# A change to a kernel

A Trainium2 kernel in Tile. Each change is traced through the code before it is run; then its result is given, and at the end why.

## The inputs

From the reference program:

~~~python
D_MODEL = 1024
BATCH = 1
SEQ = 256
DEPTH = 1
GRID_W = 64
CTX_LEN = 256
ATTN_WIDTH = 512
N_HEADS = 8
N_KV_HEADS = 2
HEAD_DIM = ATTN_WIDTH // N_HEADS
KV_REP = N_HEADS // N_KV_HEADS
KV_WIDTH = N_KV_HEADS * HEAD_DIM
CONV_WIDTH = D_MODEL - ATTN_WIDTH
CONV_HEADS = 8
CONV_K = 3
MIX_WIDTH = ATTN_WIDTH + CONV_WIDTH
IN_COLS = ATTN_WIDTH + 2 * KV_WIDTH + 3 * CONV_WIDTH
ROPE_THETA = 10000.0
ROPE_AXIS_DIM = HEAD_DIM // 2
ROPE_FREQS = ROPE_AXIS_DIM // 2
Q_BLOCK = 128
N_GROUPS = 4
EXPERTS_PER_GROUP = 8
N_EXPERTS = N_GROUPS * EXPERTS_PER_GROUP
TOP_K = 2
D_EXPERT = 768
MOE_BLOCK = 128
N_MOD = 6
EPS = 1e-6
CHUNK = 64
D_FF = 2816
FFN_RES_WEIGHT = 0.5
ADA_SUBLAYERS = 3
ADA_WIDTH = ADA_SUBLAYERS * 3 * D_MODEL
MLA_HEADS = 8
MLA_Q_RANK = 256
MLA_KV_RANK = 128
MLA_NOPE = 64
MLA_ROPE = 32
MLA_V = 64
CA_HEADS = 8
CA_HEAD_DIM = 64
CA_LEFT_CHUNKS = 8
CA_BAND = CA_LEFT_CHUNKS + 1
MAX_REL_DIST = 256
CA_WIDTH = CA_HEADS * CA_HEAD_DIM
NEG_INF = -1e30
def setup_inputs(seed=0):
    out = dict(first_inputs(seed))
    for name, value in second_inputs(seed + 1).items():
        if name != "x":
            out[name + "_2"] = value
    return out
def setup_inputs(seed=0):
    import zlib
    import numpy as np
    out = dict(_drawn_inputs(seed))
    spreads = {}
    factors = {'norm1_g': 4.949,
     'q_norm_g': 8.0,
     'k_norm_g': 8.0,
     'attn_out_g': 6.32,
     'conv_out_g': 8.0,
     'norm2_g': 4.715,
     'final_g': 2.836,
     'mla_q_norm_2': 8.0,
     'mla_kv_norm_2': 2.829,
     'rel_bias_2': 4.384,
     'ffn2_norm_2': 3.848}
    for name, (base, spread) in spreads.items():
        noise = np.random.default_rng([zlib.crc32(name.encode()), seed]).standard_normal(out[name].shape)
        drawn = base * np.exp(spread * noise) if base else spread * noise
        out[name] = __import__('jax').numpy.asarray(drawn.astype(out[name].dtype))
    for name, factor in factors.items():
        out[name] = (out[name] * factor).astype(out[name].dtype)
    return out
~~~

## The kernel

This version passes the check below. Parts that the changes do not touch are left out, as marked.

~~~python
import math
from contextlib import ExitStack
import numpy as np
import concourse.bass as bass
import concourse.tile as tile
from concourse import mybir
from concourse.bass import ds
from concourse._compat import with_exitstack
F32 = mybir.dt.float32
F32R = mybir.dt.float32r
I32 = mybir.dt.int32
AF = mybir.ActivationFunctionType
OP = mybir.AluOpType
AX = mybir.AxisListType
PSUM = bass.MemoryType.PSUM
DRAM = bass.MemoryType.DRAM
P = 128
D = 1024
KD = D // P
T = 256
# ... lines 21 to 59 left out
    I = inputs
# ... lines 61 to 89 left out
def tile_kernel(ctx: ExitStack, tc: tile.TileContext, A: dict, out: bass.AP):
    nc = tc.nc
    SB = dict(reuse_waits="tile")
    psum = {}
    def cut(**tags):
# ... lines 95 to 99 left out
        psum["pool"] = psum["stack"].enter_context(
            tc.tile_pool(name="psum_" + "_".join(tags), bufs=1, space=PSUM, **SB))
# ... lines 102 to 106 left out
    def mm_bank(name="mm"):
# ... lines 108 to 111 left out
    def split(hi, lo, src, eng=None):
        nc.scalar.copy(hi, src)
        (eng or nc.vector).tensor_tensor(lo, src, hi.bitcast(F32), op=OP.subtract)
# ... lines 115 to 118 left out
    keep = ctx.enter_context(tc.tile_pool(name="keep", bufs=1))
    small = ctx.enter_context(tc.tile_pool(name="small", bufs=2))
# ... lines 121 to 134 left out
    ones = keep.tile([P, P], F32, name="ones")
    nc.gpsimd.memset(ones, 1.0)
# ... lines 137 to 139 left out
    X = keep.tile([P, 2, D], F32, name="X")
# ... lines 141 to 146 left out
    def wide(shape, tag, name=None):
        return wides["pool"].tile(shape, F32, tag=tag, bufs=dict(tmp=2, dg=4, full=2, sq=4)[tag], name=name or tag)
    def load_part(pool, W, part):
        raws = []
        for q in range(2):
# ... lines 152 to 154 left out
            raws.append(raw)
        return raws
# ... lines 157 to 160 left out
    def gemv_steps(raws, sT, bias=None, R=None):
        ps = mm_bank("gv")
        if R is None:
            R = wide([P, 512], "tmp", "R")
        if bias is not None:
            r, row = bias
            for j in range(4):
                nc.tensor.matmul(ps[32 * j:32 * j + 32, :256], ones[r:r + 1, 0:32], row[:, 256 * j:256 * j + 256],
                                 start=True, stop=False, tile_position=(r, 32 * j))
        for k in range(KD):
            for j in range(4):
                nc.tensor.matmul(ps[32 * j:32 * j + 32, :256], sT[:, k, :],
                                 raws[k // 4][:, k % 4, 256 * j:256 * j + 256],
                                 start=(bias is None and k == 0), stop=(k == KD - 1), tile_position=(0, 32 * j))
# ... lines 175 to 177 left out
    def all_sums(acc):
        ps = mm_bank("gv")
        R = wide([P, 512], "tmp", "R")
        for j in range(4):
            nc.tensor.matmul(ps[32 * j:32 * j + 32, :256], ones[:, 0:32], acc[:, 256 * j:256 * j + 256],
                             start=True, stop=True, tile_position=(0, 32 * j))
# ... lines 184 to 192 left out
    def gemv_mod(R, dst, b, g=None, col=0):
        nc.vector.tensor_tensor(jh(dst), gemv_cols(R)[:, :, col:col + 97:32], jh(b), op=OP.add)
        if g is not None:
            nc.vector.scalar_tensor_tensor(dst, dst, 1.0, g, op0=OP.add, op1=OP.mult)
    def gemv_modp(R, dst, b, g=None):
        R, m = R[:, 0:256], R[:, 256:512]
        qk = lambda a: a.rearrange("p (q k) -> p q k", k=KD)
        nc.vector.tensor_tensor(qk(m), qk(R), ka("dsel")[:, :, None].to_broadcast([P, 32, KD]), op=OP.mult)
        nc.vector.tensor_reduce(dst, m.rearrange("p (q k) -> p k q", k=KD), axis=AX.X, op=OP.add)
        nc.vector.tensor_tensor(dst, dst, b, op=OP.add)
        if g is not None:
# ... lines 204 to 207 left out
    def row_sums_steps(raws, s, acc, brow=None):
        nc.scalar.activation(acc, raws[0][:, 0], AF.Copy, scale=s[:, 0:1])
        if brow is not None:
            r, row = brow
            nc.vector.tensor_tensor(acc[r:r + 1], acc[r:r + 1], row, op=OP.add)
        for k in range(1, KD):
            nc.vector.scalar_tensor_tensor(acc, raws[k // 4][:, k % 4], s[:, k:k + 1], acc, op0=OP.mult, op1=OP.add)
# ... lines 215 to 220 left out
    def sum_bcast_steps(acc):
        for n in range(2):
            ns = slice(512 * n, 512 * n + 512)
            ps = mm_bank("bc")
            nc.tensor.matmul(ps, ones, acc[:, ns], start=True, stop=True)
            nc.scalar.copy(acc[:, ns], ps)
            yield n
    def keep_warm(n, src, bank=acc_bank):
        ps = bank("warm")
        for i in range(n):
            nc.tensor.matmul(ps[:, 0:src.shape[-1]], ident, src, start=True, stop=True)
    dry = small.tile([P, 1], F32, name="dry", bufs=1)
    junk = small.tile([P, 512], mybir.dt.bfloat16, name="junk", bufs=1)
    def sumsq(dst, src):
        nc.scalar.activation(junk[:, 0:src.shape[-1]], src, AF.Square, accum_out=dst)
    def diag(r):
        dg = wide([P, P], "dg")
        nc.vector.tensor_scalar(dg, ident, r, None, op0=OP.mult)
        return dg
    def row_rstd(x, r=None):
        s2 = small.tile([P, 2], F32, tag="s2", bufs=4, name="s2")
        if r is None:
            r = small.tile([P, 1], F32, tag="rs", bufs=4, name="rs")
        sumsq(s2[:, 0:1], x[:, 0:512])
        nc.vector.tensor_scalar(s2[:, 0:1], s2[:, 0:1], 1.0 / D, EPS, op0=OP.mult, op1=OP.add)
        sumsq(s2[:, 1:2], x[:, 512:1024])
        nc.scalar.activation(r, s2[:, 1:2], AF.Sqrt, bias=s2[:, 0:1], scale=1.0 / D)
        nc.vector.reciprocal(r, r)
        return r
    def scale_split(hi, lo, src, sc, sh, pool_lo=False):
        full = wide([P, T], "full")
        nc.scalar.activation(hi, src, AF.Identity, bias=sh, scale=sc)
        nc.vector.tensor_scalar(full, src, sc, sh, op0=OP.mult, op1=OP.add)
        (nc.gpsimd if pool_lo else nc.vector).tensor_tensor(lo, full, hi.bitcast(F32), op=OP.subtract)
    def norm_banks(*tags):
        return [bank(tag, "xT") for tag in tags]
    def norm_T(banks, x, t, n, s2=None):
        if s2 is not None:
            sumsq(s2[:, t, n:n + 1], x[:, t, 512 * n:512 * n + 512])
        for k in range(4 * n, 4 * n + 4):
            o = (k % 2) * T + t * P
            nc.tensor.transpose(banks[k // 2][:, o:o + P], x[:, t, k * P:(k + 1) * P], ident)
    def rstd(r, s2, t):
        nc.vector.tensor_scalar(s2[:, t, 0:1], s2[:, t, 0:1], 1.0 / D, EPS, op0=OP.mult, op1=OP.add)
# ... lines 265 to 271 stand in the diff
        fulls = []
        for k in range(KD + 1):
            if k < KD:
                full = wide([P, T], "full")
                o = (k % 2) * T
                nc.vector.scalar_tensor_tensor(full, banks[k // 2][:, o:o + T], scol[:, k:k + 1], rbs,
                                               op0=OP.mult, op1=OP.mult)
                nc.scalar.activation(hi[:, k], full, AF.Identity, bias=bcol[:, k:k + 1])
                fulls.append(full)
            if k:
                j = k - 1
                nc.vector.scalar_tensor_tensor(lo[:, j], fulls[j], bcol[:, j:j + 1], hi[:, j].bitcast(F32),
                                               op0=OP.add, op1=OP.subtract)
    g_keep = ctx.enter_context(tc.tile_pool(name="g_keep", bufs=1, **SB))
    GT2 = g_keep.tile([P, D], F32, name="GT2")
    GS2 = g_keep.tile([P, D], F32, name="GS2")
    SH2 = g_keep.tile([P, D], F32, name="SH2")
    G1 = g_keep.tile([P, D], F32, name="G1")
    R5 = GT2[:, 768:1024]
    gs2p = g_keep.tile([P, KD], F32, name="gs2p")
    sh2p = g_keep.tile([P, KD], F32, name="sh2p")
    rs = g_keep.tile([P, 2], F32, name="rs")
    open_wide()
    st_ak = ExitStack()
    ak = st_ak.enter_context(tc.tile_pool(name="ak", bufs=1, **SB))
    wgr = ak.tile([P, KD, 36], F32, name="wgr")
    Lc = ak.tile([P, 36], F32, name="Lc")
    def ka(name):
        o, n = _COLS[name]
        return KA[:, o - N_KEEP:o - N_KEEP + n]
    GT1 = G1
    R4 = GS2[:, 0:512]
# ... lines 304 to 308 left out
    KA = ak.tile([P, CONST.shape[1] - N_KEEP], F32, name="KA")
# ... lines 310 to 313 left out
    vtok = GT2[:, T:T + 512].rearrange("p (a d) -> p a d", a=4)
    rinv = GT2[:, 0:T]
# ... lines 316 to 321 left out
    nc.sync.dma_start(X, A["x"][0].rearrange("(t p) d -> p t d", p=P))
# ... lines 323 to 329 left out
    nc.vector.tensor_copy(sT2, sc2_[:, :, None].to_broadcast([P, KD, 32]))
    for i in range(2):
        nc.vector.tensor_copy(sT1[:, :, 16 * i:16 * i + 16], S24[:, 8 * i:8 * i + 8, None].to_broadcast([P, 8, 16]))
    big = a1.tile([P, 16, T], F32, name="big")
    xT = big.rearrange("p (k s) t -> p k s t", s=2)
    for s_, src in ((0, C), (1, X)):
        dg = [diag(row_rstd(src[:, t])) for t in range(2)]
        for k in range(0, KD, 2):
            ps = mm_bank("xT")
            for kk in range(2):
                for t in range(2):
                    nc.tensor.matmul(ps[:, kk * T + t * P:kk * T + (t + 1) * P],
                                     src[:, t, (k + kk) * P:(k + kk + 1) * P], dg[t], start=True, stop=True)
            nc.scalar.copy(xT[:, k:k + 2, s_], ps.rearrange("p (k t) -> p k t", k=2))
    cols = a1.tile([P, 2, 2, KD], F32, name="cols")
    for part in range(2):
        R = gemv(parts.pop(part), sT1)
        v = gemv_cols(R)
        keep_warm((28, 14)[part], R[:, 0:P], mm_bank)
# ... lines 349 to 374 left out
    def head_stats(tiles, pool):
        ps = mm_bank("hs")
        for i, sq in enumerate(tiles):
            nc.tensor.matmul(ps[32 * i:32 * i + 32, :T], ka("ind"), sq, start=True, stop=True,
                             tile_position=(0, 32 * i))
# ... lines 380 to 383 left out
    def head_bcast(i, n):
        ps = mm_bank("hb")
        nc.tensor.matmul(ps[:, :T], ka(f"bsel{i}")[0:32 * n], rinv[0:32 * n], start=True, stop=True)
        return ps[:, :T]
    def square(src, eng=None):
        sq = wide([P, T], "sq")
        if eng is None:
# ... lines 391 to 394 left out
    def rope(dst, src, cos, sin, pool):
        ps = mm_bank("sw")
# ... lines 397 to 409 left out
    for i, h in ((0, hx), (1, hc)):
        kvs = [mm_bank("kv") for s_ in range(2)]
# ... lines 412 to 423 left out
    def q_tile(i):
        ps = mm_bank("q")
# ... lines 426 to 430 left out
    def q_stack(i, src):
        for half in range(2):
            nat, oth = slice(64 * half, 64 * half + 64), slice(64 - 64 * half, 128 - 64 * half)
            nc.scalar.copy(qs_[nat, 4 * half + i], src[nat])
            nc.vector.tensor_tensor(qs_[oth, 4 * half + i], src[nat], qs_[nat, 4 * half + i].bitcast(F32),
                                    op=OP.subtract)
# ... lines 437 to 439 left out
    def k_stack(c, src):
        cs = slice(c * T, (c + 1) * T)
        for half in range(2):
            nat, oth = slice(64 * half, 64 * half + 64), slice(64 - 64 * half, 128 - 64 * half)
            nc.scalar.copy(khh[nat, half, cs], src[nat])
            nc.scalar.copy(khh[oth, half, cs], src[nat])
            nc.vector.tensor_tensor(klz[nat, half, cs], src[nat], khh[nat, half, cs].bitcast(F32), op=OP.subtract)
    for half in range(2):
        oth = slice(64 - 64 * half, 128 - 64 * half)
        nc.vector.tensor_scalar(klz[oth, half], ones[oth, 0:1].to_broadcast([64, 512]), 0.0, None, op0=OP.mult)
# ... lines 450 to 476 left out
    for g in (1, 2, 0):
        raw = raw_g.pop(g)
        for i in range(4):
# ... lines 480 to 483 left out
            ps = mm_bank("g")
# ... lines 485 to 522 left out
    def load_wo(q, n):
        ns = slice(n * 512, (n + 1) * 512)
# ... lines 525 to 552 left out
    cut(S=3, o=1, tp=2, mm=2)
    st_at = ExitStack()
    at = st_at.enter_context(tc.tile_pool(name="at", bufs=1, **SB))
    sqs, pes, PTs = [], [], []
    def scores(i, t, half):
        S = bank("S", "S")
# ... lines 559 to 563 left out
        nc.vector.tensor_reduce(nm[:, 0:1], S, axis=AX.X, op=OP.max, negate=True)
        nc.vector.tensor_tensor(nm[:, 0:1], nm[:, 0:1], r, op=OP.mult)
        pe = at.tile([P, 512], F32, tag="pe", bufs=4, name="pe")
        nc.scalar.activation(pe, S, AF.Exp, bias=nm[:, 0:1], scale=r, accum_out=nm[:, 1:2])
# ... lines 568 to 586 left out
    ws = KA[:, oc:oc + KD * 36].rearrange("p (k n) -> p k n", k=KD)
# ... lines 588 to 590 left out
    def meanwhile():
        yield from merge_steps(cv, 4, "conv_out_g", cv_sq)
        for n in range(2):
            ps = mm_bank("g1")
# ... lines 595 to 599 left out
        nc.vector.tensor_tensor(ws, wgr, sh2c[:, :, None].to_broadcast([P, KD, 36]), op=OP.mult)
        gemv_mod(R4, gs2c, gcol("b_mod4"), gcol("norm2_g"))
        gemv_modp(R4, gs2p, gcol("b_mod4p"), gcol("norm2_gp"))
        nc.vector.tensor_tensor(wgr, wgr, gs2c[:, :, None].to_broadcast([P, KD, 36]), op=OP.mult)
        yield
        rows = row_sums_steps(parts.pop(6), sc2_, SH2)
        for k in gemv_steps(parts.pop(5), sT1, brow(3), R5):
            if k is not None:
                next(rows, None)
            yield
        ps = mm_bank("lc")
        for k in range(KD):
            nc.tensor.matmul(ps[:, 0:36], ones, ws[:, k], start=(k == 0), stop=(k == KD - 1))
# ... lines 613 to 616 left out
    more = meanwhile()
# ... lines 618 to 630 left out
    def add_acc(t, n, acc, gate, scale=1.0, eng=nc.vector):
        ns = slice(n * 512, (n + 1) * 512)
        tmp = wide([P, 512], "tmp")
        nc.vector.scalar_tensor_tensor(tmp, acc, scale, gate[:, ns], op0=OP.mult, op1=OP.mult)
        eng.tensor_tensor(X[:, t, ns], X[:, t, ns], tmp, op=OP.add)
# ... lines 636 to 638 left out
    def logits(n):
        if n == 0:
            Lp.extend((mm_bank("Lp"), bank("o", "Lp")))
        for t in range(2):
            sumsq(s2[:, n, t:t + 1], X[:, t, 512 * n:512 * n + 512])
        for t in range(2):
            ps = tp_bank("xT2")
            for kk in range(4):
                k = 4 * n + kk
                nc.tensor.transpose(ps[:, kk * P:(kk + 1) * P], X[:, t, k * P:(k + 1) * P], ident)
# ... lines 649 to 657 left out
    for n in range(2):
        ns = slice(n * 512, (n + 1) * 512)
        accs = [bank("S", f"wo{t}") for t in range(2)]
        ws = []
        for a, k in enumerate(order):
# ... lines 663 to 665 left out
            ws.append((a, k, wh, wl))
            if a != 6:
                for t in range(2):
                    ts = slice(t * P, (t + 1) * P)
                    for b, kk, wh, wl in ws:
                        mm3(accs[t], mhi[:, kk, ts], mlo[:, kk, ts], wh, wl, b == 0, b == 7)
                ws = []
            if n == 1 and a == 2:
                logits(0)
            elif n == 1 and a == 5:
                logits_mm(0)
                nc.scalar.activation(dry, X[:, 1, 0:1], AF.Sqrt, bias=eps, scale=0.0)
# ... lines 678 to 715 left out
    B = tabs.tile([P, 8, T], F32, name="B")
    COS = tabs.tile([P, T], F32, name="COS")
    SIN = tabs.tile([P, T], F32, name="SIN")
    m_keep = st_e.enter_context(tc.tile_pool(name="m_keep", bufs=1, **SB))
    slot = m_keep.tile([P, 2, 32], F32, name="slot")
    Wt = m_keep.tile([P, 2, 32], F32, name="Wt")
# ... lines 722 to 725 left out
    me = st_e.enter_context(tc.tile_pool(name="me", bufs=2, **SB))
# ... lines 727 to 734 left out
    keep_warm(12, X[:, 1, 0:P], mm_bank)
# ... lines 736 to 738 left out
    V.tensor_reduce(m1g[:, :, :, None], ge(Le), axis=AX.X, op=OP.max)
    V.tensor_reduce(gmax, Lg, axis=AX.X, op=OP.max)
    V.tensor_tensor(ge(eq), ge(Le), m1g[:, :, :, None].to_broadcast([P, 2, 4, 8]), op=OP.is_equal)
    V.tensor_tensor(eg, Lg, gmax.to_broadcast([P, 2, 4]), op=OP.is_equal)
    V.tensor_tensor(ge(eq), ge(eq), rev[:, None, None, 24:32].to_broadcast([P, 2, 4, 8]), op=OP.mult)
    V.tensor_tensor(eg, eg, rev[:, None, 0:4].to_broadcast([P, 2, 4]), op=OP.mult)
    V.tensor_reduce(vm[:, :, :, None], ge(eq), axis=AX.X, op=OP.max)
    V.tensor_reduce(vg, eg, axis=AX.X, op=OP.max)
    V.tensor_tensor(ge(A1), ge(eq), vm[:, :, :, None].to_broadcast([P, 2, 4, 8]), op=OP.is_equal)
    V.tensor_tensor(ne, eg, vg.to_broadcast([P, 2, 4]), op=OP.not_equal)
    other = ne[:, :, :, None].to_broadcast([P, 2, 4, 8])
    V.scalar_tensor_tensor(ge(Lm), other, NEG, ge(Le), op0=OP.mult, op1=OP.add)
    V.scalar_tensor_tensor(L2, A1, 2 * NEG, Lm, op0=OP.mult, op1=OP.add)
    V.tensor_reduce(m2, L2, axis=AX.X, op=OP.max)
    for t in range(2):
        V.scalar_tensor_tensor(eq[:, t], L2[:, t], m2[:, t], rev, op0=OP.is_equal, op1=OP.mult)
    V.tensor_reduce(v2, eq, axis=AX.X, op=OP.max)
# ... lines 756 to 758 left out
    rk = mm_bank("rk")
    nc.tensor.matmul(rk[:, 0:32], kc("tri"), A12[:, 0], start=True, stop=True)
    nc.tensor.matmul(rk[:, 32:64], kc("tri"), A12[:, 1], start=True, stop=False)
    nc.tensor.matmul(rk[:, 32:64], ones, A12[:, 0], start=False, stop=True)
    V.scalar_tensor_tensor(slot, A12, -1000.0, rk[:, 0:64].rearrange("p (t e) -> p t e", t=2), op0=OP.mult, op1=OP.add)
    def weights():
        for t in range(2):
            nc.tensor.matmul(rk[:, 64:96], ones, A12[:, t], start=(t == 0), stop=(t == 1))
        e4, gw, m1, e2, w1, W2, cm = (st(n) for n in (4, 1, 1, 1, 1, 32, 1))
        V.tensor_tensor(e4, Lg, gmax.to_broadcast([P, 2, 4]), op=OP.subtract)
        nc.scalar.activation(e4, e4, AF.Exp)
        V.tensor_reduce(m1, Lm, axis=AX.X, op=OP.max)
        V.tensor_tensor(e2, m2, m1, op=OP.subtract)
        nc.scalar.activation(e2, e2, AF.Exp)
        V.tensor_reduce(gw, e4, axis=AX.X, op=OP.add)
        V.reciprocal(gw, gw)
        V.tensor_scalar(w1, e2, 1.0, None, op0=OP.add)
        V.reciprocal(w1, w1)
        V.tensor_tensor(w1, w1, gw, op=OP.mult)
        V.tensor_tensor(e2, e2, w1, op=OP.mult)
        V.tensor_tensor(A12, A12, A1m, op=OP.subtract)
        V.tensor_tensor(Wt, A1m, w1.to_broadcast([P, 2, 32]), op=OP.mult)
        V.tensor_tensor(W2, A12, e2.to_broadcast([P, 2, 32]), op=OP.mult)
        V.tensor_tensor(Wt, Wt, W2, op=OP.add)
        cm = cm[:, 0]
        V.tensor_reduce(cm, rk[:, 64:96], axis=AX.X, op=OP.max)
        V.tensor_scalar(cm, cm, -16.5, 1.0 / 32, op0=OP.add, op1=OP.mult)
        V.tensor_copy(nblk, cm)
    FG = SH2
    yas = [GS2, G1]
    macc = [[acc_bank(f"macc{t}{n}") for n in range(2)] for t in range(2)]
    Xp = X.rearrange("p t (q k) -> p t k q", k=KD)
    def prep(g):
        oh = me.tile([P, 2, 4, 32], F32, name="oh")
        ohr = me.tile([P, 2, 4, 32], F32, name="ohr", bufs=1)
        for t in range(2):
            nc.vector.tensor_tensor(oh[:, t], slot[:, t, 4 * g:4 * g + 4, None].to_broadcast([P, 4, 32]),
                                    iota[:, None, :].to_broadcast([P, 4, 32]), op=OP.is_equal)
            nc.vector.tensor_scalar(ohr[:, t], oh[:, t], rs[:, t:t + 1], None, op0=OP.mult)
        xg = me.tile([P, KD, P], F32, name="xg", bufs=1)
        for n in range(2):
            ps = mm_bank("xg")
            for kk in range(4):
                k = 4 * n + kk
                for t in range(2):
                    nc.tensor.matmul(ps[:, kk * P:(kk + 1) * P], Xp[:, t, k], ohr[:, t],
                                     start=(t == 0), stop=(t == 1))
# ... lines 806 to 813 stand in the diff
            nc.tensor.transpose(tp[:, t * P:(t + 1) * P], oh[:, t].rearrange("p a s -> p (a s)"), ident)
        nc.vector.tensor_copy(ws, tp[:, :T])
        return ws
    def load_bias():
        rb = A["rel"]
        nc.sync.dma_start(B, bass.AP(tensor=rb.tensor, offset=rb.offset, ap=[[1, P], [512, 8], [1, T]]))
    def turn_bias():
        for h in range(0, 8, 2):
            ps = mm_bank("bw")
            nc.tensor.matmul(ps, kc("anti"), B[:, h:h + 2].rearrange("p h t -> p (h t)"), start=True, stop=True)
            nc.vector.tensor_copy(B[:, h:h + 2], ps.rearrange("p (h t) -> p h t", h=2))
        nc.vector.tensor_tensor(B[:, :, 192:256], B[:, :, 192:256],
                                kc("mask")[:, None, :].to_broadcast([P, 8, 64]), op=OP.add)
    def angles():
        V = nc.vector
        pi = GT2[:, 0:T].bitcast(I32)
        pos = A["positions_2"]
        nc.sync.dma_start(pi, bass.AP(tensor=pos.tensor, offset=pos.offset, ap=[[0, P], [1, T]]))
        ang, n = COS, SIN
        V.tensor_copy(ang, pi)
        V.tensor_scalar(ang, ang, kc("invf"), None, op0=OP.mult)
        V.tensor_scalar(n, ang, 1.0 / (2 * math.pi), None, op0=OP.mult)
        V.tensor_copy(pi, n)
        V.tensor_copy(n, pi)
        c1 = 6.28125
        c2 = float(np.float32(math.floor((2 * math.pi - c1) * 2 ** 20) / 2 ** 20))
        c3 = 2 * math.pi - c1 - c2
        for c in (c1, c2, c3):
            V.scalar_tensor_tensor(ang, n, -c, ang, op0=OP.mult, op1=OP.add)
        V.tensor_scalar(ang, ang, 3.1415925, -3.1415925, op0=OP.min, op1=OP.max)
        nc.scalar.activation(SIN, ang, AF.Sin)
        V.tensor_scalar(SIN, SIN, kc("sgn"), None, op0=OP.mult)
        V.scalar_tensor_tensor(ang, ang, -1.0, ang, op0=OP.mult, op1=OP.max)
        V.tensor_scalar(ang, ang, -1.0, math.pi / 2, op0=OP.mult, op1=OP.add)
        nc.scalar.activation(COS, ang, AF.Sin)
    def load_fg():
        nc.sync.dma_start(FG, A["final_g"][None, :].to_broadcast([P, D]))
    tables = {1: load_bias, 2: load_fg, 3: turn_bias, 4: angles}
    keep_warm(6, slot.rearrange("p t e -> p (t e)"), mm_bank)
    nxt = prep(0)
    weights()
    for g in range(8):
        xg, oh = nxt
        ya = yas[g % 2]
        for a in range(4):
            e = 4 * g + a
# ... lines 860 to 871 stand in the diff
            for t in range(2):
                for n in range(2):
# ... lines 874 to 883 stand in the diff
    nc.scalar.activation(dry, work[1][:, 0, 0:1], AF.Sqrt, bias=eps, scale=0.0)
    st_e.close()
    open_wide()
    r1 = tabs.tile([P, 2], F32, name="r1")
    tail(ctx, tc, nc, A, out, dict(
        X=X, small=small, kc=kc, ident=ident, gcol=gcol, sc2_=sc2_, row_sums=row_sums, sum_cols=sum_cols, sum_bcast=sum_bcast, B=B, COS=COS, SIN=SIN,
# ... lines 890 to 896 stand in the diff
            row = w(k)
            for j in range(4):
# ... lines 899 to 904 stand in the diff
                            gu[:, 192:384].rearrange("p (c b) -> p c b", b=6), op=OP.mult)
    nc.vector.transpose(hT.rearrange("p b c -> p (b c)"), h.rearrange("p b c -> p (b c)"))
    y = mm_bank("y")
    for b in range(6):
        row = wd(b)
# ... lines 910 to 915 stand in the diff
def overflow(tc, nc, places, nblk, A, Xp, rs, gs2p, sh2p, slot, Wt, iota, ident, macc, gain, mm_bank, tp_bank):
    Wg, Wu, Wd = A["w_gate"][0], A["w_up"][0], A["w_down"][0]
    row, B, COS, SIN = places
    y = B[0:32, 0:4].rearrange("p h t -> p (h t)")
    xg = B[:, 4].rearrange("p (k s) -> p k s", k=KD)
    ws = B[0:32, 5]
    work = B[:, 6, 0:192], *(a.rearrange("p (b c) -> p b c", b=6) for a in (B[:, 7, 0:192], COS[:, 0:192]))
    base, sl, wt = SIN[:, 0:1], SIN[:, 2:4], SIN[:, 4:6]
    oh, ow, ohr = (SIN[:, 64 * i:64 * i + 64].rearrange("p (t s) -> p t s", t=2) for i in (1, 2, 3))
    n = nc.values_load(nblk[0:1, 0:1], min_val=0, max_val=7)
    with tc.If(n > 0):
        with tc.For_i(0, 32, 1) as e:
            nc.vector.memset(base, 0.0)
            with tc.For_i(0, n, 1):
                nc.vector.tensor_scalar(base, base, 32.0, None, op0=OP.add)
                nc.vector.tensor_scalar(sl, slot[:, :, ds(e, 1)].rearrange("p t e -> p (t e)"), base, None,
                                        op0=OP.subtract)
                nc.vector.tensor_copy(wt, Wt[:, :, ds(e, 1)].rearrange("p t e -> p (t e)"))
                for t in range(2):
                    nc.vector.tensor_scalar(oh[:, t], iota, sl[:, t:t + 1], None, op0=OP.is_equal)
                    nc.vector.tensor_scalar(ow[:, t], oh[:, t], wt[:, t:t + 1], None, op0=OP.mult)
                    nc.vector.tensor_scalar(ohr[:, t], oh[:, t], rs[:, t:t + 1], None, op0=OP.mult)
                ps = mm_bank("oxg")
                for k in range(KD):
                    for t in range(2):
                        nc.tensor.matmul(ps[:, 32 * k:32 * k + 32], Xp[:, t, k], ohr[:, t],
                                         start=(t == 0), stop=(t == 1))
                for k in range(KD):
                    nc.scalar.activation(xg[:, k], ps[:, 32 * k:32 * k + 32], AF.Identity, bias=sh2p[:, k:k + 1],
                                         scale=gs2p[:, k:k + 1])
                tp = tp_bank()
                for t in range(2):
                    nc.tensor.transpose(tp[0:32, t * P:(t + 1) * P], ow[:, t], ident)
                nc.vector.tensor_copy(ws, tp[0:32, :T])
                def rows(W, w):
                    v = W[ds(e, 1)].rearrange("e (p k) n -> p (e k) n", p=P)
                    def load(k):
                        piece = row[:, 0:w]
# ... lines 954 to 956 left out
                expert(nc, work, mm_bank, xg, rows(Wg, 768), rows(Wu, 768), rows(Wd, D),
                       [y[:, 256 * j:256 * j + 256] for j in range(4)], gain)
                for t in range(2):
                    for c in range(2):
                        nc.tensor.matmul(macc[t][c], ws[:, t * P:(t + 1) * P], y[:, c * 512:(c + 1) * 512],
                                         start=False, stop=False)
def tail(ctx, tc, nc, A, out, H):
    SB, X, small, B, COS, SIN = (H[n] for n in ("SB", "X", "small", "B", "COS", "SIN"))
    kc, ident, gcol, eps = H["kc"], H["ident"], H["gcol"], H["eps"]
    norm_banks, norm_T, norm_rows, norm_out, rstd, sumsq, ones = (H[n] for n in (
        "norm_banks", "norm_T", "norm_rows", "norm_out", "rstd", "sumsq", "ones"))
    rope, mm3, split, diag, square, add_acc = (H[n] for n in ("rope", "mm3", "split", "diag", "square", "add_acc"))
    mm_bank, tp_bank, acc_bank, load_cols = (H[n] for n in ("mm_bank", "tp_bank", "acc_bank", "load_cols"))
    cut, bank = H["cut"], H["bank"]
# ... lines 971 to 975 left out
    mods, G1, G2 = H["mods"], H["G1"], H["GT2"]
# ... lines 977 to 1015 left out
    def gate_up(w, banks=None):
        if banks is None:
            pg = mm_bank("pg")
# ... lines 1019 to 1028 left out
    def ffn(Wi, Wo, gate, plan, rate, then, first=None, pre=None, last=None):
        with tc.tile_pool(name="ffn", bufs=2, side="right", **SB) as fp:
            accs = [[acc_bank(f"dn{t}{n}") for n in range(2)] for t in range(2)]
            raws = {}
            places = dict(wh=([P, KD, 2, P], F32R), sg=([P, T], F32), gh=([P, T], F32R), gl=([P, T], F32R),
                          rawd=([P, 2, D], F32), dh=([P, D], F32R), dl=([P, D], F32R), wl=([P, KD, 2, P], F32R))
            order = places if pre is None else ("wh", "wl", "rawd", "sg", "gh", "gl", "dh", "dl")
# ... lines 1036 to 1038 left out
            def load(c, raw=None):
# ... lines 1040 to 1042 left out
                raws[c] = raw, rd
            def wtile():
                return ftile("wh"), ftile("wl")
            def split_up(w, c, f, s, eng=None):
                split(w[0][:, :, s], w[1][:, :, s], raws[c][0][:, :, s, f * P:(f + 1) * P], eng)
            ahead_of = {}
            def up_w(c, f):
                if f == 0:
                    load(c)
                wt = ahead_of[c, f] = wtile()
                for s in range(2):
                    split_up(wt, c, f, s)
            def up(c, f, between=None):
                if pre is not None and c == 0 and 2 * f < len(pre[1]):
                    pg = pre[1][2 * f:2 * f + 2]
                else:
                    if (c, f) not in ahead_of:
                        up_w(c, f)
                    wt = ahead_of.pop((c, f))
                    pg = gate_up([(wt[0][:, :, s], wt[1][:, :, s]) for s in range(2)], ("acc", "acc") if c + f == 0 else None)
                if c + f == 0:
                    up_w(*((0, 1) if pre is None else (1, 0)))
                if between is not None:
                    between()
                sg, gh, gl = ftile("sg"), ftile("gh"), ftile("gl")
                nc.scalar.activation(sg, pg[0], AF.Silu)
                V.tensor_tensor(sg, sg, pg[1], op=OP.mult)
                split(gh, gl, sg)
                if between is not None:
                    nc.scalar.activation(dry, sg[:, 0:1], AF.Sqrt, bias=eps, scale=0.0)
                return gh, gl
            def down_w(c, f):
                dh, dl = ftile("dh"), ftile("dl")
                split(dh, dl, raws[c][1][:, f])
                return dh, dl
            def down(c, f, gh, gl, dh, dl, t, n):
                ts, ns = slice(t * P, (t + 1) * P), slice(n * 512, (n + 1) * 512)
                mm3(accs[t][n], gh[:, ts], gl[:, ts], dh[:, ns], dl[:, ns],
                    c == 0 and f == 0, c == 10 and f == 1)
            if pre is None:
                wt = ahead_of[0, 0] = wtile()
# ... lines 1084 to 1091 stand in the diff
            else:
                load(0, pre[0])
            todo, extra, sums, ws, more = [], None, [], [], []
            def ending():
                ws.extend(down_w(*d) for d in ((10, 0), (10, 1)))
                if last is not None:
                    more.append(last(wtile))
                    next(more[0])
            for c in range(11):
                for f in range(2):
                    todo.append((c, f) + up(c, f, ending if c + f == 11 else None))
                    if len(todo) > 1 and c + f < 11:
                        d = todo.pop(0)
                        w = down_w(*d[0:2])
                        for t in range(2):
                            for n in range(2):
                                down(*d, *w, t, n)
                    for done in sums:
                        done()
                    sums.clear()
                    if c == 1 and f == 0 and first is not None:
                        first()
                    if c == 9 and f == 1 and last is not None:
                        first_mix.append(load_cols(0, 416, W, ring))
                    if c > 0:
                        extra = extra or ada(plan, fp)
                        for i in range(rate):
                            done = next(extra, None)
                            if done:
                                sums.append(done)
            for m in more:
                next(m)
            with tc.manual_schedule(engines=CHAIN):
                for t in range(2):
                    for n in range(2):
                        for d, w in zip(todo, ws):
                            down(*d, *w, t, n)
                        add_acc(t, n, accs[t][n], gate, 0.5, nc.gpsimd if last is None and t == 0 else V)
# ... lines 1130 to 1132 left out
    macc, FG, wide, r1, dry, keep_warm = (H[n] for n in ("macc", "FG", "wide", "r1", "dry", "keep_warm"))
    rt = small.tile([P, 2], F32, name="rt", bufs=1)
# ... lines 1135 to 1138 left out
    def closing():
        for t in range(2):
            V.tensor_scalar(X[:, t], X[:, t], r1[:, t:t + 1], None, op0=OP.mult)
    def ahead(t, n, tags=("mm", "mm", "mm", "tp"), rb="acc"):
# ... lines 1143 to 1145 left out
        norm_T(nb["banks"], X, t, n, s2)
        if i in {}:
            keep_warm({}[i], X[:, t, 512 * n:512 * n + 128])
        if i == 2:
            rstd(rt[:, 0:1], s2, 0)
        elif i == 3:
            nb["rb"] = bank(rb, "rb")
            norm_rows(nb["rb"], rt[:, 0:1], 0)
            rstd(rt[:, 1:2], s2, 1)
            norm_rows(nb["rb"], rt[:, 1:2], 1)
            keep_warm(14, X[:, t, 512 * n:512 * n + 128])
            nb["i"] = -1
    def mixed(scol, bcol):
        norm_out(nb["banks"], nb["rb"], scol, bcol, hh, hl)
    W = A["w_in_2"][0]
    first_mix = []
    def lead(wtile):
# ... lines 1163 to 1166 left out
        for k in range(KD):
            split(kv4[0][:, k], kv4[1][:, k], raw[:, k, None, 384:416].to_broadcast([P, 4, 32]))
# ... lines 1169 to 1180 left out
            first_mix.append(ps)
    run = ffn(A["ffn1_w_in_2"][0], A["ffn1_w_out_2"][0], G1, [
        ("gate", 2, G1), ("cols", 3, 2, None), ("cols", 4, 3, "mix_norm_2"), ("gate", 5, G2), ("cols", 6, 4, None),
        ("cols", 7, 5, "ffn2_norm_2")], 3, ahead, closing, last=lead)
    next(run)
    next(run)
    with tc.manual_schedule(engines=CHAIN):
        banks = norm_banks("mm", "mm", "mm", "tp")
        def start(t, n):
            ns = slice(n * 512, (n + 1) * 512)
            V.tensor_tensor(X[:, t, ns], macc[t][n], FG[:, ns], op=OP.mult)
            sumsq(sa[:, t, n:n + 1], macc[t][n])
            norm_T(banks, X, t, n)
        def sq_v(t):
            sq = wide([P, 512], "tmp")
            V.scalar_tensor_tensor(sq, X[:, t, 512:1024], 1.0, X[:, t, 512:1024], op0=OP.mult, op1=OP.mult,
                                   accum_out=s2[:, t, 1:2])
        def sums(t):
            a, b = sa[:, t, 0:1], sa[:, t, 1:2]
            V.tensor_tensor(a, a, b, op=OP.add)
            V.tensor_scalar(b, a, EPS / D, EPS * EPS, op0=OP.mult, op1=OP.add)
            V.scalar_tensor_tensor(b, s2[:, t, 1:2], 1.0 / D, b, op0=OP.mult, op1=OP.add)
            nc.scalar.activation(rt[:, t:t + 1], s2[:, t, 0:1], AF.Sqrt, bias=b, scale=1.0 / D)
        start(0, 0)
        start(0, 1)
        sq_v(0)
        sumsq(s2[:, 0, 0:1], X[:, 0, 0:512])
        start(1, 0)
        sums(0)
        start(1, 1)
        sq_v(1)
        sumsq(s2[:, 1, 0:1], X[:, 1, 0:512])
# ... lines 1213 to 1220 stand in the diff
            nc.scalar.activation(r1[:, t:t + 1], sa[:, t, 0:1], AF.Sqrt, bias=eps, scale=1.0 / D)
        V.reciprocal(r1, r1)
    tc.no_sync_barrier()
    next(run, None)
    cut(acc=3, mm=2, po=1, tp=2)
    st_mp = ExitStack()
    mp = st_mp.enter_context(tc.tile_pool(name="mix", bufs=1, **SB))
    oB = [mp.tile([P, 4, T], F32R, name=n) for n in ("oBh", "oBl")]
    cq = mp.tile([P, 4, T], F32, name="cq")
    ck = mp.tile([P, 4, T], F32, name="ck")
    sga = mp.tile([P, KD, T], F32, name="sga")
    vA, vB = (H[n].rearrange("p (t n) -> p t n", t=2) for n in ("GS2", "SH2"))
    def wpair(shape=(KD, P)):
        return [mp.tile([P] + list(shape), F32R, tag=t, bufs=3, name=t) for t in ("wh", "wl")]
    def project(raw, c, dst, M=P):
        for i in range(M // P):
            wh, wl = wpair()
            split(wh, wl, raw[:, :, c + i * P:c + (i + 1) * P])
            for k in range(KD):
                mm3(dst[:, i * T:(i + 1) * T], wh[:, k], wl[:, k], hh[:, k], hl[:, k], k == 0, k == KD - 1)
    def halves(ps):
        return ps.rearrange("p (a t) -> p a t", a=2)
    def fillers():
        for dst, c0 in ((cq, 416), (ck, 928)):
            raw = load_cols(c0, 512, W, ring)
            for i in range(2):
                ps = acc_bank("cqk")
                project(raw, 256 * i, ps, 256)
                nc.scalar.activation(dst[:, 2 * i:2 * i + 2], halves(ps), AF.Copy, scale=0.125 if dst is cq else 1.0)
                yield
        raw = load_cols(1440, 512, W, ring)
        ps = [acc_bank("cv") for t in range(2)]
        for k in range(0, KD, 2):
            wh, wl = wpair((2, 512))
            split(wh, wl, raw[:, k:k + 2])
            for kk in range(2):
                for t in range(2):
                    ts = slice(t * P, (t + 1) * P)
# ... lines 1259 to 1297 left out
    ps = mm_bank("lm")
    nc.tensor.matmul(ps[:, :T], ones, square(lat[:, 2], nc.gpsimd), start=True, stop=True)
    sq = [square(lat[:, i], nc.gpsimd) for i in range(2)]
    for t in range(2):
        for i in range(2):
            nc.tensor.matmul(ps[:, T + t:T + t + 1], sq[i][:, t * P:(t + 1) * P], ones[:, 0:1],
# ... lines 1304 to 1315 left out
    for i in range(2):
        ps = acc_bank("qp")
        for k in range(2):
            for a in range(4):
                nc.tensor.matmul(ps[32 * a:32 * a + 32, :T], uq[:, k, 4 * i + a, 64:96], lat[:, k],
                                 start=(k == 0), stop=(k == 1), tile_position=(0, 32 * a))
# ... lines 1322 to 1327 left out
    for i in range(4):
        ps = acc_bank("qn")
        for k in range(2):
            for a in range(2):
                nc.tensor.matmul(ps[64 * a:64 * a + 64, 0:T], uq[:, k, 2 * i + a, 0:64], lat[:, k],
                                 start=(k == 0), stop=(k == 1), tile_position=(0, 64 * a))
        for a in range(2):
            nc.tensor.matmul(ps[64 * a:64 * a + 64, T:2 * T], ukv[:, 2 * i + a, 0:64], lat[:, 2],
                             start=True, stop=True, tile_position=(0, 64 * a))
# ... lines 1337 to 1345 left out
    SEG = ((0, slice(0, P)), (1, slice(P, P + T)))
    def weigh(i, score, bias, scale=None):
        pes = []
        for a in range(2):
            h = 2 * i + a
            S = mm_bank("S")
# ... lines 1352 to 1357 left out
            V.tensor_reduce(m3[:, 0:3], src.rearrange("p (a k) -> p a k", a=3), axis=AX.X, op=OP.max, negate=True)
            V.tensor_tensor(m3[:, 1:2], m3[:, 1:2], m3[:, 2:3], op=OP.min)
            if scale is not None:
                V.tensor_tensor(m3[:, 0:2], m3[:, 0:2], scale, op=OP.mult)
            for t, cs in SEG:
                nc.scalar.activation(pe[:, cs], src[:, cs], AF.Exp, bias=m3[:, t:t + 1],
                                     scale=1.0 if scale is None else scale[:, t:t + 1],
# ... lines 1365 to 1370 left out
    def attend(i, pes, v, o):
# ... lines 1372 to 1380 left out
        for kt in range(2):
            for a in range(2):
                h = 2 * i + a
                hp = slice(64 * a, 64 * a + 64)
                if kt == 0:
                    nc.tensor.matmul(po[hp, 0:T], v[:, 0, h * 64:h * 64 + 64], PTs[a][:, 0:T],
                                     start=True, stop=False, tile_position=(0, 64 * a))
                else:
                    nc.tensor.matmul(po[hp, P:T], v[:, 1, h * 64:h * 64 + 64], PTs[a][:, T:384],
                                     start=False, stop=True, tile_position=(0, 64 * a))
# ... lines 1391 to 1402 left out
    def score_b(h):
        hp = slice(64 * (h % 2), 64 * (h % 2) + 64)
# ... lines 1405 to 1422 left out
    for br, (Wb, o) in enumerate(((A["w_branch_a_2"][0], oA), (A["w_branch_b_2"][0], oB))):
        raw = ring.tile([P, 4, D], F32, tag="raw", name="raw")
        nc.sync.dma_start(raw, Wb.rearrange("(k p) n -> p k n", p=P))
        for i in range(4):
# ... lines 1427 to 1433 left out
            ii = slice(2 * i, 2 * i + 2)
# ... lines 1435 to 1438 left out
    raws = []
    for n in range(2):
        raw = ring.tile([P, KD, 512], F32, tag="raw", name="raw")
        nc.sync.dma_start(raw, A["w_out_2"][0][:, 512 * n:512 * n + 512].rearrange("(k p) n -> p k n", p=P))
        raws.append(raw)
    pre = [load_up(A["ffn2_w_in_2"][0], 0), []]
    for n in range(2):
        accs = [acc_bank(f"wo{t}") for t in range(2)]
        ws = []
        for k in range(0, KD, 2):
            wh, wl = wpair((2, 512))
            split(wh, wl, raws[n][:, k:k + 2])
            ws += [(k + kk, wh[:, kk], wl[:, kk]) for kk in range(2)]
            if n == 1 and k == KD - 4:
                continue
            for t in range(2):
                ts = slice(t * P, (t + 1) * P)
                for kk, wh, wl in ws:
                    mm3(accs[t], hh[:, kk, ts], hl[:, kk, ts], wh, wl, kk == 0, kk == KD - 1)
            ws = []
# ... lines 1459 to 1475 left out
    fg = H["GT2"]
    def close(t, n):
        ns = slice(512 * n, 512 * n + 512)
        sumsq(s2[:, t, n:n + 1], X[:, t, ns])
        if t == 1:
            rstd(rt[:, n:n + 1], s2, n)
            if n == 0:
                nc.gpsimd.tensor_tensor(X[:, t, ns], X[:, t, ns], fg[:, ns], op=OP.mult)
        if t + n == 2:
            for i in range(2):
                r = rt[:, i:i + 1]
                V.reciprocal(r, r)
                for m in (1, 0):
                    ms = slice(512 * m, 512 * m + 512)
                    if i == 1 and m == 0:
                        nc.scalar.activation(X[:, i, ms], X[:, i, ms], AF.Copy, scale=r)
                    else:
                        V.scalar_tensor_tensor(X[:, i, ms], X[:, i, ms], r, fg[:, ms], op0=OP.mult, op1=OP.mult)
                    nc.sync.dma_start(out[0, i * P:(i + 1) * P, ms], X[:, i, ms])
    nc.scalar.dma_start(fg, A["final_norm_2"][None, :].to_broadcast([P, D]))
# ... lines 1496 to 1522 left out
~~~

## The check

Each version is built for the chip and then run in the instruction-level simulator with its race detector on. The run must end, and the outputs must be finite and agree with the reference within bounds. A version can fail by a data race, a semaphore race, a deadlock, NaN or inf, wrong values, a read of memory that it has not written, or a refusal by the build. The simulator fills memory that was never written with NaN and refuses most reads of bytes that still belong to an earlier tile. Tile gives a tile its slot at its first write; tiles of one tag take their slots in the order in which the code first writes them, while other ready work may be reordered; a deadlock over slots is found when the kernel is built.

## Change 1, to the kernel above

~~~diff
--- before.py
+++ after.py
@@ -265,7 +265,9 @@
         nc.scalar.activation(r, s2[:, t, 1:2], AF.Sqrt, bias=s2[:, t, 0:1], scale=1.0 / D)
     def norm_rows(rb, r, t):
         nc.vector.reciprocal(r, r)
-        nc.tensor.matmul(rb[:, t * P:(t + 1) * P], ones, diag(r), start=True, stop=True)
+        dg = diag(r)
+        nc.tensor.matmul(rb[:, t * P:(t + 1) * P], ones, dg, start=True, stop=True)
+        return dg
     def norm_out(banks, rb, scol, bcol, hi, lo):
         rbs = wide([P, T], "sq", "rbs")
         nc.scalar.copy(rbs, rb[:, 0:T])
@@ -806,8 +808,12 @@
                 nc.scalar.activation(xg[:, k], ps[:, kk * P:(kk + 1) * P], AF.Identity, bias=sh2p[:, k:k + 1],
                                      scale=gs2p[:, k:k + 1])
         return xg, oh
-    def back(g, oh):
-        nc.gpsimd.tensor_tensor(oh, oh, Wt[:, :, 4 * g:4 * g + 4, None].to_broadcast([P, 2, 4, 32]), op=OP.mult)
+    def back(g, oh, one=None):
+        if one is not None:
+            for t in range(2):
+                nc.vector.tensor_copy(oh[:, t], one[:, t, None].to_broadcast([P, 4, 32]))
+        else:
+            nc.gpsimd.tensor_tensor(oh, oh, Wt[:, :, 4 * g:4 * g + 4, None].to_broadcast([P, 2, 4, 32]), op=OP.mult)
         ws = me.tile([P, T], F32, name="ws")
         tp = tp_bank()
         for t in range(2):
@@ -860,12 +866,22 @@
             wg, wu, wd = (lambda k, h=[pieces.pop(0) for i in range(2)], n=n: h[k // n][:, k % n]
                           for n in (4, 4, 3))
             work = me.tile([P, 192], F32, name="sg"), *(me.tile([P, 6, 32], F32, name=n) for n in ("h", "hT"))
+            last = e == 31
             expert(nc, work, mm_bank, xg[:, :, 32 * a:32 * a + 32], wg, wu, wd,
-                   [ya[32 * a:32 * a + 32, 256 * j:256 * j + 256] for j in range(4)], R5)
+                   None if last else [ya[32 * a:32 * a + 32, 256 * j:256 * j + 256] for j in range(4)], R5,
+                   yl if last else None, (lambda n: keep_warm(n, X[:, 1, 0:P], mm_bank)) if last else None)
             for i in range(6):
                 load_piece()
             if a == 1:
                 ws = back(g, oh)
+                if g == 7:
+                    ws4 = back(g, me.tile([P, 2, 4, 32], F32, name="oh"), oh[:, :, 3])
+                    yl = me.tile([P, T], F32, name="xg", bufs=1)
+            if g == 7 and a == 2:
+                for t in range(2):
+                    for n in range(2):
+                        nc.tensor.matmul(macc[t][n], ws[0:96, t * P:(t + 1) * P],
+                                         ya[0:96, n * 512:(n + 1) * 512], start=False, stop=False)
             if a == 3 and g < 7:
                 nxt = prep(g + 1)
         if g == 2:
@@ -874,10 +890,20 @@
                     nc.tensor.matmul(macc[t][n], ident, X[:, t, n * 512:(n + 1) * 512], start=False, stop=False)
         if g in tables:
             tables[g]()
+        if g == 7:
+            for i in range(2):
+                for t in range(2):
+                    for n in range(2):
+                        j = 2 * n + (t + i) % 2
+                        js = slice(32 * j, 32 * j + 32)
+                        nc.tensor.matmul(macc[t][n][:, 256 * (j % 2):256 * (j % 2) + 256],
+                                         ws4[js, t * P:(t + 1) * P], yl[js], start=False, stop=(i == 1),
+                                         tile_position=(32 * j, 0))
+            break
         for t in range(2):
             for n in range(2):
                 nc.tensor.matmul(macc[t][n], ws[:, t * P:(t + 1) * P], ya[:, n * 512:(n + 1) * 512],
-                                 start=(g == 0), stop=(g == 7))
+                                 start=(g == 0), stop=False)
         if g == 0:
             overflow(tc, nc, (SH2, B, COS, SIN), nblk, A, Xp, rs, gs2p, sh2p, slot, Wt, iota, ident, macc, R5,
                      mm_bank, tp_bank)
@@ -890,7 +916,7 @@
         load_part=load_part, ones=ones, row_rstd=row_rstd, norm_T=norm_T, norm_banks=norm_banks, norm_rows=norm_rows, norm_out=norm_out, rstd=rstd, sumsq=sumsq, rope=rope, mm3=mm3, split=split, mm_bank=mm_bank,
         tp_bank=tp_bank, acc_bank=acc_bank, eps=eps, load_cols=load_cols, SB=SB, diag=diag, macc=macc, dry=dry, keep_warm=keep_warm, FG=FG, wide=wide, r1=r1,
         sh_f1=sh_f1, sc_f1=sc_f1, square=square, mods=mods, G1=G1, GT2=GT2, GS2=GS2, SH2=SH2, add_acc=add_acc, cut=cut, bank=bank))
-def expert(nc, work, mm_bank, xg, wg, wu, wd, dsts, gain):
+def expert(nc, work, mm_bank, xg, wg, wu, wd, dsts, gain, whole=None, warm=None):
     gu = mm_bank("gu")
     for s, w in ((0, wg), (1, wu)):
         for k in range(KD):
@@ -899,6 +925,8 @@
                 nc.tensor.matmul(gu[32 * j:32 * j + 32, 192 * s:192 * s + 192], xg[:, k],
                                  row[:, 192 * j:192 * j + 192], start=(k == 0), stop=(k == KD - 1),
                                  tile_position=(0, 32 * j))
+            if warm and k in (3, 7):
+                warm(10)
     sg, h, hT = work
     nc.scalar.activation(sg, gu[:, 0:192], AF.Silu)
     nc.vector.tensor_tensor(h.rearrange("p b c -> p c b"), sg.rearrange("p (c b) -> p c b", b=6),
@@ -910,6 +938,11 @@
         for j in range(4):
             nc.tensor.matmul(y[32 * j:32 * j + 32, 0:256], hT[:, b], row[:, 256 * j:256 * j + 256],
                              start=(b == 0), stop=(b == 5), tile_position=(0, 32 * j))
+        if warm and b == 2:
+            warm(5)
+    if whole is not None:
+        nc.vector.tensor_tensor(whole, y[:, 0:256], gain, op=OP.mult)
+        return
     for j in range(4):
         nc.vector.tensor_tensor(dsts[j], y[32 * j:32 * j + 32, 0:256],
                                 gain[32 * j:32 * j + 32], op=OP.mult)
@@ -1084,8 +1117,9 @@
                 load(0)
                 yield
                 nc.gpsimd.tensor_copy(wt[0][:, :, 0], raws[0][0][:, :, 0, 0:P])
-                nc.gpsimd.tensor_tensor(wt[1][:, :, 0], raws[0][0][:, :, 0, 0:P], wt[0][:, :, 0].bitcast(F32),
-                                        op=OP.subtract)
+                for k in range(0, KD, 2):
+                    nc.gpsimd.tensor_tensor(wt[1][:, k:k + 2, 0], raws[0][0][:, k:k + 2, 0, 0:P],
+                                            wt[0][:, k:k + 2, 0].bitcast(F32), op=OP.subtract)
                 yield
                 split_up(wt, 0, 0, 1, nc.gpsimd)
                 yield
@@ -1213,8 +1247,7 @@
         rb = acc_bank("rb")
         norm_rows(rb, rt[:, 0:1], 0)
         sums(1)
-        norm_rows(rb, rt[:, 1:2], 1)
-        keep_warm(24, X[:, 1, 512:640])
+        keep_warm(8, norm_rows(rb, rt[:, 1:2], 1))
         next(run)
         norm_out(banks, rb, H["sc_f1"], H["sh_f1"], hh, hl)
         for t in range(2):
~~~

### Trace

1. The diff, in order.
- `norm_rows` names the `diag(r)` tile (tag `dg`, 4 slots) and returns it.
- `back` gains `one`: with it, VectorE copies one expert's 32 columns into four blocks, and the multiply by `Wt` is skipped.
- The expert loop treats e=31 apart. `dsts` is None, and a `whole` target `yl` of [128,256] is passed, with tag `xg` and `bufs=1`. A warm callback is passed as well.
- At g=7, a=1 a second `back` builds `ws4` (tags `oh`, `ws`, `tp`). At a=2 four K=96 matmuls add experts 28 to 30 to `macc`.
- After g=7, eight K=32 row-tile matmuls add expert 31, then `break`. The ordinary closing matmul becomes `stop=False`.
- `expert` gains `whole` and `warm`.
- One GpSimd subtraction is cut into four pieces of two k.
- `keep_warm(24, X...)` becomes `keep_warm(8, dg)`.

2. `norm_rows`. The other callers ignore the return value. In the tail, `keep_warm(8, norm_rows(rb, rt[:, 1:2], 1))` reads a [128,128] F32 tile that `diag` has written in full. `src.shape[-1]` is 128, as it was with `X[:, 1, 512:640]`. The bank is still the default `acc_bank`, one tile, allocated at the same place. The `dg` tile lives eight matmuls longer, and a later `diag` waits on those PE reads, which wait on nothing later. This closes.

3. `back` with `one`. `oh[:, :, 3]` is [128,2,32], so `one[:, t, None]` is [128,1,32], broadcast to [128,4,32], which equals the shape of `oh[:, t]`. Is the source already weighted? `ws = back(g, oh)` comes first and its GpSimd multiply writes `oh` in place. The VectorE copy reads those bytes, so Tile records a read after write across engines. Block 3 is therefore onehot × `Wt[:, :, 31]`. After the transpose, row 32j+s of `ws4` holds the weight of slot s of expert 31 for every j in 0..3.

4. Slots of tags `oh` and `ws`, two each from `me` with `bufs=2`. `oh(6)` and `oh(7)` are the live pair; the new tile takes the slot of `oh(6)`, whose last reads are the transposes in `back(6)`, issued at g=6, a=1. `ws(7)` follows `ws(5)` and `ws4` follows `ws(6)`, whose last readers are the closing matmuls of g=6, ahead of anything in g=7. `ws(7)` is read at a=2 and `ws4` after a=3, and no third allocation follows. `tp` is drained by a VectorE copy before the second use. No cycle appears.

5. `yl` shares the single slot of `xg(7)`, which experts 30 and 31 still read after the `me.tile` call. Could `yl` overwrite `xg(7)`, or wait on it for ever? The slot is given at the first write, `nc.vector.tensor_tensor(whole, y[:, 0:256], gain, ...)`. That write needs `y`, which needs `hT`, `h` and `gu`, so every read of `xg[:, :, 96:128]` precedes it by data. The release of `xg(7)` depends on those reads and on the tile's earlier writes and reads, and none of these waits on `yl`. No `prep` follows, because of `g < 7`. 1024 bytes fit inside the 4096-byte slot. The ordering holds in both directions.

6. The operands of that write. `y[:, 0:256]` is PSUM, fully written by four column tiles j=0..3 with `start=(b == 0)`. `gain` is `R5`, [128,256] in SBUF. That is one PSUM input, legal for VectorE. The old code multiplied quadrant j by `gain[32 * j:32 * j + 32]`, so the full-width product is elementwise the same, kept at partitions 32j.

7. Warm calls. `mm_bank("warm")` is taken while `gu` is open, at k=3 and 7 for s=0 and 1, and once while `y` is open. Are there enough banks? `mm_bank` and the cut for this phase are left out. The tail opens `norm_banks("mm", "mm", "mm", "tp")` while `macc`, allocated here, is still live, so three `mm` tiles live together are already used. Here only one is held plus a warm one, and warm banks have no reader beyond PE. Since `gu` and the warm tile are distinct banks, the warm `start=True` cannot clear the bits of `gu`; the Trainium skill's page "PSUM — Partial Sum Buffer" limits that clearing to the bank written. `X` and `ident` were written long before.

8. The K=96 matmuls at g=7, a=2. `ws[0:96]` holds blocks a=0..2, and `ya[0:96]` was filled by experts 28, 29 and 30, the last just above in the same trip. `ya[96:128]` keeps g=5 values and is never read. Both operands start at partition 0. Bits of `macc` have been set over all 512 columns since g=0 with `start=True`, so `start=False` adds.

9. The eight matmuls, run by hand as (t,n):j. i=0: (0,0):0, (0,1):2, (1,0):1, (1,1):3. i=1: (0,0):1, (0,1):3, (1,0):0, (1,1):2. Each (t,n) gets j=2n and 2n+1 once, into columns 256·(j%2). `y` in quadrant j holds output columns 256j, that is n=j//2 and half j%2, so the placement is right. Shapes: stationary [32,128], moving [32,256], output [128,256], rows 32j matching `tile_position=(32 * j, 0)`.

10. Do different row tiles meet in one bank? The PSUM page warns that TensorE writes from different row tiles into one bank may collide, and Tile's bank tracking gives them queue order only. In the written order the four of i=0 use four banks and four row tiles. `macc[0][0]` is next touched by the fifth, on row tile 1, which the third occupies. The Trainium skill's TensorE page says that matmuls start and complete in program order and the same row group is not run concurrently, so the fifth comes behind the third, which itself ends after the first. The sixth sits behind the fourth likewise; the seventh (row 0) is behind the fifth and its bank was last used by the third; the eighth uses `macc[1][1]`, last used by the fourth, and follows the sixth in order. The staggered `(t + i) % 2` keeps every reuse of a bank behind a same-row matmul.

11. The stop flags. For each bank `stop=(i == 1)` lands on one half only; the other half ends with `stop=False`. Does the data suffer? The PSUM page states that `last_mm` has no observable effect and that a synchronised read of a partial sum is allowed. The tail's reads of `macc[t][n]` depend on both writes by Tile's tracking. What the builder makes of the half is not shown.

12. `break` skips only the closing matmul and the `g == 0` overflow, neither due at g=7 any more. `work[1]` for the `dry` activation is the `h` of e=31, written. In `yl if last else None` the name `yl` is looked up only when `last` is true, and by then it exists.

13. The GpSimd pieces k=0,2,4,6 cover KD=8, all in SBUF with the same arithmetic; the later reader waits on all four by overlap.

14. Weighing: no step found a missing write, a bad index or a slot cycle. The riskiest new access is the row-tile pair into each `macc` bank, closed by `j = 2 * n + (t + i) % 2`; a smaller doubt is the half bank without `stop`. The forecast is that the version passes.

Verdict before the run: it passes the check (chance of passing: 80 in 100).

### Result

The version failed with a data race.

~~~text
PsumBankConflict: PSUM bank conflict (core 0): PE WRITE(macc00_2147) and the earlier PE WRITE(macc00_2147) both use PSUM bank 3, partitions 0-31, and nothing orders them: the earlier instruction is PE instruction #4176 and engine PE is only synchronized with PE instructions through #4175. PSUM collision: two Tensor Engine matmuls from different row tiles (stationary operands at SBUF partitions 0 and 32, tiling mode 32x128) write the same PSUM bank quadrant (partitions 0-127 and 0-127) without ordering. The PE array runs different row tiles of one tiling mode concurrently; on trn2 this is NRT error 1004 (PSUM_COLLISION) at 4 or more fp32 columns per matmul and silently wrong sums at 1-2 columns.
Prior Instruction I-6370 :  PE Matmult wait:S[DVE_49]>=558 out=[dt.float32@macc00_2147_set:[[512, 128], [1, 256]]] in=[dt.float32@xg_6118_set:[[256, 32], [1, 256]], dt.float32@ws_6113_set:[[256, 32], [1, 128]]] start_tensor_calc=False stop_tensor_calc=False tile_size=(32, 128) tile_position=(0, 0) 
Current Instruction I-6374 :  PE Matmult out=[dt.float32@macc00_2147_set+256:[[512, 128], [1, 256]]] in=[dt.float32@xg_6118_set+8192:[[256, 32], [1, 256]], dt.float32@ws_6113_set+8192:[[256, 32], [1, 128]]] start_tensor_calc=False stop_tensor_calc=True tile_size=(32, 128) tile_position=(32, 0)  update:S[PE_49]+=5
~~~

## Trying a fix

Step 10 met this fault and dismissed it. The earlier write I-6370 (SBUF partition 0) and the current I-6374 (partition 32) are the first and fifth matmuls, row tiles 0 and 1 in mode 32x128, both into macc00, PSUM bank 3. Nothing orders #4176 before the fifth: following another matmul in its row group proves no completion. All four banks repeat it. Each bank needs one row tile.

~~~diff
--- before.py
+++ after.py
@@ -877,4 +877,12 @@
                 if g == 7:
                     ws4 = back(g, me.tile([P, 2, 4, 32], F32, name="oh"), oh[:, :, 3])
+                    ws5 = GT2[:, 0:T]
+                    for j in range(4):
+                        js = slice(32 * j, 32 * j + 32)
+                        if j % 2:
+                            nc.vector.tensor_copy(ws5[js], ws4[js])
+                            nc.vector.memset(ws4[js], 0.0)
+                        else:
+                            nc.vector.memset(ws5[js], 0.0)
                     yl = me.tile([P, T], F32, name="xg", bufs=1)
             if g == 7 and a == 2:
@@ -895,9 +903,8 @@
                 for t in range(2):
                     for n in range(2):
-                        j = 2 * n + (t + i) % 2
-                        js = slice(32 * j, 32 * j + 32)
-                        nc.tensor.matmul(macc[t][n][:, 256 * (j % 2):256 * (j % 2) + 256],
-                                         ws4[js, t * P:(t + 1) * P], yl[js], start=False, stop=(i == 1),
-                                         tile_position=(32 * j, 0))
+                        js = slice(64 * n, 64 * n + 64)
+                        nc.tensor.matmul(macc[t][n][:, 256 * i:256 * i + 256],
+                                         (ws4, ws5)[i][js, t * P:(t + 1) * P], yl[js], start=False, stop=(i == 1),
+                                         tile_position=(64 * n, 0))
             break
         for t in range(2):
~~~

With K=64, these matmuls write bank (t,n) only from row tile 64n, so queue order suffices among them. Zeroed odd blocks in ws4 and zeroed even blocks in ws5 leave exactly one 32-row block per output half. GT2[:, 0:T] was last scratch for the angles at g=4, and R5 lies beyond it, so no space is added. Risks are a GT2 use in left-out lines and a second fault hidden behind this one; neither looks likely. Chance of passing: 83 in 100.

The patched version passed the check.

The run confirms that with one row tile per `macc` bank among these matmuls the race is gone and the values stay within bounds; the patched version was not run on a chip. The patch cures the fault. The try says that each bank needs one row tile; that is sufficient but not required, since two row tiles may also use one bank if a synchronization orders them. The patch gives up the four-way row split for two 64-row tiles and adds six VectorE writes at g=7, a=1. That `GT2[:, 0:T]` is free then rests partly on left-out lines; the check raised nothing against it.

## Why change 1 failed

The deciding rule is in the message and on the Trainium skill's page "PSUM — Partial Sum Buffer": different row tiles may not access one bank at the same time, and software must order them. Tile gives two TensorE instructions queue order only. That is enough within one row tile, not across two of one tiling mode. Disjoint columns do not help, since the rule goes by bank.

Before the change, g=7 closed with `ws[:, t * P:(t + 1) * P]` over all 128 partitions. Such a matmul takes every row of the array, so no bank received two row tiles there.

A chip would be harmed by overlapping writes: the page reports error 1004 from 4 fp32 columns, and these write 256. Whether this stagger overlaps them on silicon was not run.

The trace in hindsight. Step 10 went wrong. It cited the warning about row tiles and then closed it with "the fifth comes behind the third, which itself ends after the first" and with `(t + i) % 2`. Start and completion in program order do not keep a later matmul from starting before an earlier one ends. The TensorE page that step 10 cites shows matmuls of different row tiles starting about 4 ns apart and completing in order, which is compatible with overlap.

Waiting behind the third on row group 1 was taken as ordering against the first on row group 0. The premise that the same row group is not run concurrently does not carry this: that page says the drain of one matmul overlaps the fill of the next, so the fifth need not start after the third has ended.

Step 14 named this pair as the riskiest access and then accepted the stagger as closure. The `stop` doubt of step 11 was not what the message reported, and the patched version passes with `stop=(i == 1)` on half banks unchanged.

To carry over. When matmuls at different row positions write one PSUM bank, accumulating or not, list the row tile of every write per bank and 32-partition quadrant. Two row tiles of one tiling mode that write one bank quadrant need a synchronization between them, or each row tile needs a bank of its own; issue order or staggering among TensorE matmuls does not supply it.
